# A change to a kernel

A Trainium2 kernel in Tile for eight cores. Each change is traced through the code before it is run; then its result is given, and at the end why.

## The inputs

From the reference program:

~~~python
D_MODEL = 1024
BATCH = 1
SEQ = 1024
DEPTH = 1
D_MIX = D_MODEL
GDN_HEADS = 4
GDN_HEAD_DIM = 128
GDN_WIDTH = GDN_HEADS * GDN_HEAD_DIM
POOL_WINDOWS = (2, 4, 8, 16)
POOL_GROUPS = len(POOL_WINDOWS)
POOL_WIDTH = D_MIX - GDN_WIDTH
POOL_GROUP_DIM = POOL_WIDTH // POOL_GROUPS
CONV_K = 4
CHUNK = 64
D_FF = ((8 * D_MODEL // 3 + 255) // 256) * 256
D_IN = 4 * GDN_WIDTH + 2 * GDN_HEADS + POOL_WIDTH
N_MOD = 9
EPS = 1e-6
kernel_name = "hybrid_gdn_pool_macaron_adaln"
_drawn_inputs = setup_float32
def setup_float32(seed: int = 0) -> dict:
    key = jax.random.key(0)
    ks = jax.random.split(key, 24)
    f32 = jnp.float32
    L, D = DEPTH, D_MODEL
    def nrm(k, shape, scale):
        return jax.random.normal(k, shape, f32) * scale
    def gain(k, shape):
        return 1.0 + 0.02 * jax.random.normal(k, shape, f32)
    dt = jnp.exp(jax.random.uniform(ks[11], (L, GDN_HEADS), f32, np.log(1e-3), np.log(1e-1)))
    return {
        "x": nrm(ks[0], (BATCH, SEQ, D), 1.0),
        "c": nrm(ks[1], (BATCH, D), 1.0),
        "w_ada": nrm(ks[2], (L, D, N_MOD * D), 0.5 * D ** -0.5),
        "b_ada": nrm(ks[3], (L, N_MOD * D), 0.01),
        "norm_ffn1": gain(ks[4], (L, D)),
        "ffn1_gate": nrm(ks[5], (L, D, D_FF), D ** -0.5),
        "ffn1_up": nrm(ks[6], (L, D, D_FF), D ** -0.5),
        "ffn1_down": nrm(ks[7], (L, D_FF, D), D_FF ** -0.5),
        "norm_mix": gain(ks[8], (L, D)),
        "w_in": nrm(ks[9], (L, D, D_IN), D ** -0.5),
        "conv_w": nrm(ks[10], (L, CONV_K, 3 * GDN_WIDTH), CONV_K ** -0.5),
        "a_log": jnp.log(jax.random.uniform(ks[12], (L, GDN_HEADS), f32, 1.0, 16.0)),
        "dt_bias": dt + jnp.log(-jnp.expm1(-dt)),
        "gdn_norm": gain(ks[13], (L, GDN_HEAD_DIM)),
        "pool_w": nrm(ks[14], (L, POOL_GROUPS, POOL_GROUP_DIM, POOL_GROUP_DIM), POOL_GROUP_DIM ** -0.5),
        "pool_scale": gain(ks[15], (L, POOL_WIDTH)),
        "w_out": nrm(ks[16], (L, D_MIX, D), D_MIX ** -0.5),
        "norm_ffn2": gain(ks[17], (L, D)),
        "ffn2_gate": nrm(ks[18], (L, D, D_FF), D ** -0.5),
        "ffn2_up": nrm(ks[19], (L, D, D_FF), D ** -0.5),
        "ffn2_down": nrm(ks[20], (L, D_FF, D), D_FF ** -0.5),
        "final_norm": gain(ks[21], (D,)),
    }
def setup_float32(seed=0):
    import zlib
    import numpy as np
    out = dict(_drawn_inputs(seed))
    spreads = {}
    factors = {'b_ada': 5.518,
     'norm_ffn1': 8.0,
     'norm_mix': 8.0,
     'a_log': 2.745,
     'gdn_norm': 38.744,
     'pool_scale': 28.714,
     'norm_ffn2': 40.699,
     'final_norm': 7.84}
    for name, (base, spread) in spreads.items():
        noise = np.random.default_rng([zlib.crc32(name.encode()), seed]).standard_normal(out[name].shape)
        drawn = base * np.exp(spread * noise) if base else spread * noise
        out[name] = __import__('jax').numpy.asarray(drawn.astype(out[name].dtype))
    for name, factor in factors.items():
        out[name] = (out[name] * factor).astype(out[name].dtype)
    return out
def setup_inputs():
    return {k: jnp.asarray(v).astype(jnp.bfloat16) for k, v in setup_float32(0).items()}
~~~

## The kernel

This version passes the check below. Parts that the changes do not touch are left out, as marked.

~~~python
import math
import concourse.bass as bass
from concourse import mybir
from concourse.libnrt import PhysicalAddress, get_dma_mask_from_physical, logical_to_physical_core_id
BF = mybir.dt.bfloat16
F32 = mybir.dt.float32
I32 = mybir.dt.int32
AF = mybir.ActivationFunctionType
ALU = mybir.AluOpType
AX = mybir.AxisListType
GROUPS = [list(range(8))]
ALL = ("core_a", "core_b", "hbm")
# ... lines 13 to 18 stand in the diff
KSTEPS = [[(3 * r + c, r) for r in range(7)] + ([(21, 7)] if c == 2 else []) for c in range(3)]
def input_shard_spec():
    return {"w_ada": (None, ALL, None), "c": (None, ALL)}
def kernel(tc, ins, outs):
    nc = tc.nc
    pid = nc.partition_id()
    with (
        tc.sbuf_pool(name="const", bufs=1) as cp,
        tc.sbuf_pool(name="big", bufs=1) as bp,
        tc.sbuf_pool(name="arena_w", bufs=1) as aw,
        tc.sbuf_pool(name="arena_p", bufs=1) as ap,
        tc.sbuf_pool(name="work", bufs=2) as wp,
# ... lines 31 to 33 left out
    ):
        _body(tc, nc, pid, ins, outs, cp, bp, aw, ap, wp, op, pp, pq)
def _body(tc, nc, pid, ins, outs, cp, bp, aw, ap, wp, op, pp, pq):
    def bank(name, dtype=F32):
        return pp.tile([128, 512 if dtype == F32 else 1024], dtype, tag="bank", name=name)
    def bank2(name, dtype=F32):
        return pq.tile([128, 512 if dtype == F32 else 1024], dtype, tag="bank2", name=name)
    def H(t, h):
        return t[:, h * 128:(h + 1) * 128]
    def pv(t, n):
        return t.rearrange("p (h t) -> p h t", h=n)
    def W(name, shape, dtype, offset):
        return aw.tile(shape, dtype, name=name, offset=offset)
    def P(name, shape, dtype, offset):
        return ap.tile(shape, dtype, name=name, offset=offset)
    def exchange(out, in_, **kw):
        with tc.collective(replica_groups=GROUPS, shared_outs=[out], sems=1) as cc:
            (recv,) = cc.sems
            inc = cc.remote_dma_broadcast_einops(out, in_, remote_sem=recv, **kw)
            cc.wait_inc(recv, inc, acquire=[out])
    def dep(later, earlier, sync=True):
        tc.add_manual_dep(later.ins, earlier.ins.name, mybir.DependencyInfo(
            mybir.DependencyClass.Sync if sync else mybir.DependencyClass.NoSync, mybir.DependencyReason.DATA), reason="order")
    tab = {"load": None, "users": []}
    def table(name):
        ld = nc.scalar.preload_act_table_set(name)
        for ins_ in tab["users"]:
            dep(ld, ins_, False)
        tab["load"], tab["users"] = ld, []
    def act_t(*a, **kw):
        ins_ = nc.scalar.activation(*a, **kw)
        dep(ins_, tab["load"], False)
        tab["users"].append(ins_)
        return ins_
    loads = []
    def load(out, in_, lag=3):
        ins_ = nc.sync.dma_start(out=out, in_=in_)
        if lag and len(loads) >= lag:
            dep(ins_, loads[-lag])
        loads.append(ins_)
        return ins_
# ... lines 75 to 81 stand in the diff
    nc.sync.dma_start(out=wadaA[:, 0:2048], in_=ins["w_ada"][0, :, 0:2048])
    load(xt[:, 2], xv[:, 2])
    load(xt[:, 3], xv[:, 3], 0)
# ... lines 85 to 97 stand in the diff
    nc.sync.dma_start(out=rowb[8:16, :], in_=ins["norm_ffn2"][0].rearrange("(a p) -> a p", p=128))
    nc.sync.dma_start(out=rowb[16:20, :], in_=ins["pool_scale"][0].rearrange("(a p) -> a p", p=128))
# ... lines 100 to 106 stand in the diff
    load(u1[:, 4:8], uv1[:, 4:8, bass.ds(off, 384)])
    xo = P("xo", [128, 1024], BF, 40448)
    load(xo[:], ins["x"][0, bass.ds(pid * 128, 128), :])
    xh = P("xh", [HL, 1024], BF, 42496)
    nc.sync.dma_start(out=xh[:], in_=ins["x"][0, bass.ds(hoff, HL), :])
    alog = cp.tile([128, 4], BF, name="alog")
    nc.sync.dma_start(out=alog[:], in_=ins["a_log"][0].partition_broadcast(128))
    dtb = cp.tile([128, 4], BF, name="dtb")
    nc.sync.dma_start(out=dtb[:], in_=ins["dt_bias"][0].partition_broadcast(128))
    load(wadaA[:, 2048:3584], ins["w_ada"][0, :, 2048:3584])
    load(wadaA[:, 3584:5120], ins["w_ada"][0, :, 3584:5120])
    wd1 = bp.tile([128, 22, 1024], BF, name="wd1", tag="wd")
    wdv = ins["ffn1_down"][0].rearrange("(g p) d -> p g d", p=128)
    for g in range(0, 22, 2):
        load(wd1[:, g:g + 2], wdv[:, g:g + 2])
    pw = bp.tile([128, 4, 128], BF, name="pw")
    load(pw[:], ins["pool_w"][0].rearrange("g i o -> i g o"))
    fnb = bp.tile([128, 1024], BF, name="fnb")
# ... lines 125 to 131 left out
    ident = cp.tile([128, 128], BF, name="ident")
# ... lines 133 to 135 left out
    epst = cp.tile([128, 1], F32, name="epst")
# ... lines 137 to 151 left out
    vec = cp.tile([128, 101], F32, name="vec")
    def modpart(lo, hi, nm, wada, base):
        n = hi - lo
        ps = bank("ps_mod" + nm)
# ... lines 156 to 161 left out
        exchange(every[:], part[:], repeat="R p f -> S p R f")
        return every, cpy
    def modsum(lo, hi, every):
        i1 = nc.vector.tensor_reduce(modc[:, lo:hi], every[:].rearrange("p r f -> p f r"), axis=AX.X, op=ALU.add)
        nc.vector.tensor_tensor(modc[:, lo:hi], modc[:, lo:hi], vec[:, lo:hi], op=ALU.add)
        return i1
    sc = cp.tile([128, 3, 8], F32, name="sc")
    def scales(i, m, v):
        nc.vector.tensor_scalar(sc[:, i], modc[:, m * 8:m * 8 + 8], 1.0, None, op0=ALU.add)
        return nc.vector.tensor_tensor(sc[:, i], sc[:, i], vec[:, v:v + 8], op=ALU.mult)
    def warm(n, after=None, bk=None):
        ps = (bk or bank)("warm")
        mm = after
        for _ in range(n):
            m1 = nc.tensor.matmul(ps[:, 0:256], lhsT=ones[:], rhs=wsrc[:], start=True, stop=True)
            if mm is not None:
# ... lines 178 to 210 stand in the diff
                    dep(i1, last["a"], False)
            else:
                i1 = nc.vector.scalar_tensor_tensor(junk[:], xt[:, i], 1.0, xt[:, i], op0=ALU.mult, op1=ALU.mult,
# ... lines 214 to 226 stand in the diff
        for k in range(8):
            ps = bank2("ps_tr", BF)
            for i in range(4):
                nc.tensor.transpose(ps[:, i * 128:(i + 1) * 128], xt[:, hf * 4 + i, k * 128:(k + 1) * 128], ident[:])
            dst = hT[:, k, hf * 512:(hf + 1) * 512]
            if k in (1, 4, 7):
                last["a"] = nc.scalar.activation(dst, ps[:, 0:512], AF.Identity, scale=sc[:, 0, k:k + 1], bias=modc[:, k:k + 1])
            else:
                last["v"] = nc.vector.tensor_scalar(dst, ps[:, 0:512], sc[:, 0, k:k + 1], modc[:, k:k + 1],
                                                    op0=ALU.mult, op1=ALU.add)
    norm_half(0)
    lastv = last["v"]
    def gate_up(gt, ut, rhs, width, nm, place, recvs):
# ... lines 240 to 242 left out
        def gate(c, hf):
            pgs[c] = bank("ps_g%d" % c)
# ... lines 245 to 269 left out
        for c in range(3):
            recvs.append(place("rc%s%d" % (nm, c), [128, 8, width], BF, 16384 + (3 + c) * 16 * width))
        with tc.collective(replica_groups=GROUPS, shared_outs=[r_[:] for r_ in recvs], sems=3) as cc:
            sems = cc.sems
            incs = []
            for c in range(3):
                gate(c, 1)
                up(c, 1)
                incs.append(cc.remote_dma_broadcast_einops(recvs[c][:], acts[c][:], remote_sem=sems[c],
                                                           rearrange="R p S f -> S p R f"))
                if c == 1:
                    cc.wait_inc(sems[0], incs[0], acquire=[recvs[0][:]])
            cc.wait_inc(sems[1], incs[1], acquire=[recvs[1][:]])
            cc.wait_inc(sems[2], incs[2], acquire=[recvs[2][:]])
    rc1 = []
    ffn1 = gate_up(g1, u1, lambda k, hf: hT[:, k, hf * 512:(hf + 1) * 512], TE, "1", P, rc1)
# ... lines 286 to 291 stand in the diff
    table("silu_and_others")
    trif = W("trif", [128, 128], F32, 1600)
    nc.gpsimd.memset(trif[:], 1.0)
    nc.gpsimd.affine_select(out=trif[:], in_=trif[:], compare_op=ALU.is_ge, fill=0.0, base=0,
                            pattern=[[1, 128]], channel_multiplier=-1)
    tri = cp.tile([128, 128], BF, name="tri")
    dep(nc.vector.tensor_copy(tri[:], trif[:]), lastv, False)
# ... lines 299 to 302 left out
    maskt = cp.tile([128, 128], F32, name="maskt")
    nc.gpsimd.memset(maskt[:], 0.0)
    nc.gpsimd.affine_select(out=maskt[:], in_=maskt[:], compare_op=ALU.is_ge, fill=-1e30, base=0,
                            pattern=[[1, 128]], channel_multiplier=-1)
    ii = W("ii", [128, 128], I32, 0)
    nc.gpsimd.iota(ii[:], pattern=[[0, 128]], base=0, channel_multiplier=1)
    jj = W("jj", [128, 128], I32, 512)
# ... lines 310 to 329 left out
    for g in range(4):
# ... lines 331 to 335 left out
        nc.vector.tensor_scalar(head, head, -1.0 / w, None, op0=ALU.add)
        nc.vector.tensor_scalar(head, head, flagn[:], 1.0 / w, op0=ALU.mult, op1=ALU.add)
    win = W("win", [128, 8, 2568], BF, 0)
    winv = ins["w_in"][0].rearrange("(k p) f -> p k f", p=128)
    for lo_, hi_ in ((2048, 2304), (512, 768), (768, 1024), (1024, 1280), (1280, 1536), (0, 256), (256, 512),
                     (1536, 1792), (1792, 2048), (2304, 2568)):
        for k in (0, 4):
            load(win[:, k:k + 4, lo_:hi_], winv[:, k:k + 4, lo_:hi_])
    next(ffn1)
    xoT = op.tile([128, 8, TE], BF, name="xoT")
    hm = cp.tile([128, 2, 8], F32, name="hm")
    everyb, _ = modpart(16, 40, "b", wadaA, 0)
# ... lines 348 to 354 stand in the diff
    for q in range(2):
        ps = bank2("ps_xo", BF)
        for k in range(4):
            nc.tensor.transpose(ps[:, k * 128:(k + 1) * 128], xo[:, (4 * q + k) * 128:(4 * q + k + 1) * 128], ident[:])
        nc.vector.tensor_copy(xoT[:, 4 * q:4 * q + 4, HL:TE], ps[:, 0:512].rearrange("p (k t) -> p k t", t=128))
    ps = bank2("ps_xh", BF)
    for k in range(8):
        nc.tensor.transpose(ps[:, k * HL:(k + 1) * HL], xh[:, k * 128:(k + 1) * 128], ident[0:HL, 0:HL])
    nc.vector.tensor_copy(xoT[:, :, 0:HL], ps[:, 0:8 * HL].rearrange("p (k t) -> p k t", t=HL))
    next(ffn1, None)
    table("natural_log_exp_and_others")
    JB = [(0, 3), (3, 6), (6, 8)]
    dps = [bank("ps_d%d" % b) for b in range(3)]
    for c in range(2):
        for n, (g, r) in enumerate(KSTEPS[c]):
            for b, (j0, j1) in enumerate(JB):
                for j in range(j0, j1):
                    nc.tensor.matmul(dps[b][:, (j - j0) * TE:(j - j0 + 1) * TE],
# ... lines 373 to 384 left out
    def norm_T(xT, w, si, shift, out, nm):
        ps = bank("ps_n" + nm)
        for j0, j1 in JB:
            sq = wp.tile([128, 3 * TE], BF, name="sqn")
            nc.scalar.activation(sq[:, 0:(j1 - j0) * w], xT[:, j0:j1].rearrange("p j t -> p (j t)"), AF.Square)
            for j in range(j0, j1):
                mm = nc.tensor.matmul(ps[:, 0:w], lhsT=ones[:], rhs=sq[:, (j - j0) * w:(j - j0 + 1) * w], start=j == 0, stop=j == 7)
# ... lines 392 to 411 left out
    h2T = op.tile([128, 8, TE], BF, name="h2T")
# ... lines 413 to 442 left out
    ps = bank2("ps_ba")
# ... lines 444 to 463 left out
    def project(ch, bk, ev=None):
        ps = bk("ps_pj%d" % ch)
        for m in range(2):
            for k in range(8):
                nc.tensor.matmul(ps[:, m * PRE:(m + 1) * PRE], lhsT=win[:, k, (ch + m) * 128:(ch + m + 1) * 128],
                                 rhs=h2T[:, k, TE - PRE:TE], start=(m == 0 and k == 0), stop=(m == 1 and k == 7))
        src = ps[:, 0:2 * PRE].rearrange("p (m t) -> p m t", t=PRE)
        nc.vector.tensor_scalar(pre[:, ch:ch + 2, 0:4], src[:, :, 0:4], flag[:], None, op0=ALU.mult)
        (ev or nc.scalar.copy)(pre[:, ch:ch + 2, 4:PRE], src[:, :, 4:PRE])
    def conv(ch, bk, dst, n):
        ps = bk("ps_cv%d" % ch)
        for h in range(n):
            for t in range(4):
                nc.tensor.matmul(H(ps, h), lhsT=diag[:, t * 12 + ch + h], rhs=pre[:, ch + h, t + 1:t + 129],
                                 start=(h == 0 and t == 0), stop=(h == n - 1 and t == 3))
        th = wp.tile([128, 512], F32, name="ri")
        act_t(th[:, 0:n * 128], ps[:, 0:n * 128], AF.Tanh, scale=0.5)
        nc.vector.scalar_tensor_tensor(dst, th[:, 0:n * 128], 1.0, ps[:, 0:n * 128], op0=ALU.add, op1=ALU.mult)
    kS = P("kS", [128, 512], BF, 24672)
    qS = P("qS", [128, 512], BF, 25696)
# ... lines 484 to 488 left out
    ps = bank2("ps_gc")
# ... lines 490 to 493 left out
    tt = cp.tile([128, 12], F32, name="tt")
# ... lines 495 to 499 left out
    pgc = bank2("ps_gcb")
# ... lines 501 to 505 left out
    Lm = P("Lm", [128, 7, 512], BF, 30208)
# ... lines 507 to 511 left out
    DT, Dn, psG = [None, None], [None, None], [None, None]
    idb = ident[:].unsqueeze(1).to_broadcast([128, 2, 128])
    for p in range(2):
        sq = wp.tile([128, 256], BF, name="sqk")
        nc.scalar.activation(sq[:], kS[:, p * 256:(p + 1) * 256], AF.Square)
        psG[p] = bank("ps_G")
        for m in range(2):
            nc.tensor.matmul(H(psG[p], m), lhsT=H(kS, 2 * p + m), rhs=H(kS, 2 * p + m), start=m == 0, stop=False)
        for m in range(2):
            nc.tensor.matmul(psG[p][:, 256 + m:257 + m], lhsT=H(sq, m), rhs=ones[:, 0:1], start=False, stop=m == 1)
        dn = wp.tile([128, 256], F32, name="dn")
        for m in range(2):
            h = 2 * p + m
            nc.vector.scalar_tensor_tensor(H(dn, m), H(pgc, h), tt[:, h:h + 1], maskn[:], op0=ALU.subtract, op1=ALU.add)
        act_t(decn[:, p * 256:(p + 1) * 256], dn[:], AF.Exp, scale=-1.0)
    for p in range(2):
        h2 = slice(2 * p, 2 * p + 2)
        nc.vector.tensor_scalar(ssk[:, h2], psG[p][:, 256:258], 4.0 * EPS, None, op0=ALU.add)
        nc.vector.reciprocal(rk2[:, h2], ssk[:, h2])
        nc.vector.tensor_tensor(brk2[:, h2], rk2[:, h2], beta[:, h2], op=ALU.mult)
# ... lines 532 to 538 stand in the diff
        for m in range(2):
            nc.tensor.transpose(H(ps, m), H(Lm[:, 0], 2 * p + m), ident[:])
        Dn[p] = wp.tile([128, 256], BF, name="Dn%d" % p)
# ... lines 542 to 573 stand in the diff
        src = wadaB1[:, j * 128:(j + 1) * 128] if j < 16 else wadaB2[:, (j - 16) * 128:(j - 15) * 128]
        nc.tensor.matmul(ps[:, j:j + 1], lhsT=src, rhs=cs[:], start=True, stop=True)
    partc = cp.tile([128, n], F32, name="partc")
    nc.vector.tensor_copy(partc[:], ps[:, 0:n])
    everyc = cp.tile([128, 8, n], F32, name="everyc")
    exchange(everyc[:], partc[:], repeat="R p f -> S p R f")
    modsum(40, 72, everyc)
    scales(2, 7, 88)
    pT = P("pT", [128, 4, TE], F32, 27744)
    for q in range(2):
        ps = bank2("ps_p")
        for m in range(2):
            for k in range(8):
                col = 2056 + (2 * q + m) * 128
                nc.tensor.matmul(ps[:, m * TE:(m + 1) * TE], lhsT=win[:, k, col:col + 128],
                                 rhs=h2T[:, k, :], start=(m == 0 and k == 0), stop=(m == 1 and k == 7))
        nc.scalar.copy(pT[:, 2 * q:2 * q + 2, :], ps[:, 0:2 * TE].rearrange("p (m t) -> p m t", t=TE))
# ... lines 591 to 595 left out
    lo = 0
    pooled = wp.tile([128, 512], F32, name="ri")[:].rearrange("p (g t) -> p g t", t=128)
# ... lines 598 to 607 left out
    ps = bank2("ps_kn", BF)
    for h in range(4):
        nc.tensor.transpose(H(ps, h), H(kS, h), ident[:])
    for h in range(4):
        nc.vector.tensor_scalar(kd[:, h], H(ps, h), et[:, 8 + h:9 + h], None, op0=ALU.mult)
        nc.scalar.activation(ruw[:, h, 128:256], H(ps, h), AF.Identity, scale=bege[:, h:h + 1])
    rka = cp.tile([128, 4], F32, name="rka")
    rkb = cp.tile([128, 4], F32, name="rkb")
    nc.vector.tensor_scalar(rka[:].bitcast(I32), ssk[:].bitcast(I32), -0.5, float(0x5F3759DF), op0=ALU.mult, op1=ALU.add)
    for _ in range(3):
        nc.vector.tensor_tensor(rkb[:], rka[:], rka[:], op=ALU.mult)
        nc.vector.scalar_tensor_tensor(rkb[:], rkb[:], -0.5, ssk[:], op0=ALU.mult, op1=ALU.mult)
        nc.vector.scalar_tensor_tensor(rka[:], rkb[:], 1.5, rka[:], op0=ALU.add, op1=ALU.mult)
    nc.vector.scalar_tensor_tensor(rka[:], rka[:], 0.5, beta[:], op0=ALU.mult, op1=ALU.mult)
    for p in range(2):
        project(8 + 2 * p, bank2)
    conv(8, bank2, vS[:], 4)
    ps = bank2("ps_vn", BF)
    for h in range(4):
        nc.tensor.transpose(H(ps, h), H(vS, h), ident[:])
    for h in range(4):
        nc.scalar.activation(ruw[:, h, 0:128], H(ps, h), AF.Identity, scale=rka[:, h:h + 1])
# ... lines 630 to 667 stand in the diff
    cc = cm.__enter__()
    sem1, sem2 = cc.sems
    u = op.tile([128, 4, 128], BF, name="u")
    wn = op.tile([128, 4, 128], BF, name="wn")
    send1 = op.tile([128, 8, 192], BF, name="send1")
    s1v = send1[:].rearrange("p (h t) c -> p h t c", t=2)
    for p in range(2):
        h2 = slice(2 * p, 2 * p + 2)
        ps = bank("ps_uw")
        for m in range(2):
            nc.tensor.matmul(ps[:, m * 256:(m + 1) * 256], lhsT=H(DT[p], m), rhs=ruw[:, 2 * p + m], start=m == 0, stop=m == 1)
        pw_ = ps[:].rearrange("p (m c) -> p m c", c=256)
        nc.vector.tensor_scalar(wn[:, h2], pw_[:, :, 128:256], -1.0, None, op0=ALU.mult)
        nc.scalar.copy(u[:, h2], pw_[:, :, 0:128])
        ps = bank("ps_AB")
        for m in range(2):
            nc.tensor.matmul(H(ps, m), lhsT=ident[:], rhs=cdi[:, 2 * p + m], start=m == 0, stop=False)
        for m in range(2):
            nc.tensor.matmul(H(ps, m), lhsT=wn[:, 2 * p + m], rhs=kd[:, 2 * p + m], start=False, stop=False)
        for m in range(2):
            lastab = nc.tensor.matmul(H(ps, 2 + m), lhsT=kd[:, 2 * p + m], rhs=u[:, 2 * p + m], start=False, stop=m == 1)
        nc.scalar.copy(s1v[:, h2, 0, 0:128], pv(ps[:, 0:256], 2))
        nc.vector.tensor_copy(s1v[:, h2, 1, 0:128], pv(ps[:, 0:256], 2))
# ... lines 691 to 696 stand in the diff
        dep(mm, lastab, False)
# ... lines 698 to 712 stand in the diff
                w_half(m, b)
# ... lines 714 to 739 stand in the diff
    nc.vector.memset(epsq[:], 512.0 * EPS * EPS)
    og = wp.tile([128, 512], F32, name="ri")
    for p in range(2):
        pp_ = slice(p * 256, (p + 1) * 256)
        pso = bank("ps_o")
        for m in range(2):
            dep(nc.tensor.matmul(H(pso, m), lhsT=u[:, 2 * p + m], rhs=H(inT, 2 * p + m), start=m == 0, stop=False), prev, False)
        for m in range(2):
            h = 2 * p + m
            nc.tensor.matmul(H(pso, m), lhsT=recv2[:, 2 * h:2 * h + 2].rearrange("p a b -> p (a b)"), rhs=H(qp, h),
                             start=False, stop=m == 1)
        sq = wp.tile([128, 256], BF, name="sqk")
        nc.scalar.activation(sq[:], pso[:, 0:256], AF.Square)
        ps = bank("ps_on")
        nc.tensor.matmul(ps[:, 0:256], lhsT=ones[:], rhs=sqq[:, pp_], start=True, stop=False)
        laston = nc.tensor.matmul(ps[:, 0:256], lhsT=ones[:], rhs=sq[:], start=False, stop=True)
        ro = wp.tile([128, 256], F32, name="dn")
        act_t(ro[:], ps[:, 0:256], AF.Ln, scale=1.0 / 128, bias=epsq[:])
# ... lines 758 to 764 stand in the diff
    warm(12, laston)
    w_out((0, 1))
    x2T = P("x2T", [128, 8, 128], F32, 16384)
    for b in range(2):
        for j in range(4):
            for m in (2, 3):
                nc.tensor.matmul(H(wps[b], j), lhsT=wo[:, m, (4 * b + j) * 128:(4 * b + j + 1) * 128], rhs=mix[:, m],
                                 start=False, stop=(j == 3 and m == 3))
        for j in range(4):
            d = 4 * b + j
            if d in (1, 4, 6):
                t_ = P("x2s%d" % d, [128, 128], F32, 23552 + 512 * d)
                nc.scalar.activation(t_[:], H(wps[b], j), AF.Identity, scale=modc[:, 40 + d:41 + d])
                nc.gpsimd.tensor_tensor(x2T[:, d], t_[:], x1T[:, d, HL:TE], op=ALU.add)
            else:
                nc.vector.scalar_tensor_tensor(x2T[:, d], H(wps[b], j), modc[:, 40 + d:41 + d], x1T[:, d, HL:TE],
                                               op0=ALU.mult, op1=ALU.add)
# ... lines 782 to 784 left out
    for q in range(2):
        ps = bank("ps_x2")
        for k in range(4):
            mm = nc.tensor.transpose(H(ps, k), x2T[:, 4 * q + k], identf[:])
            dep(mm, last["nm"], False)
        dep(nc.scalar.copy(x2n[:, q * 512:(q + 1) * 512], ps[:]), last["na"], False)
    hinc = [cc.remote_dma_broadcast_einops(hall[q][:], h3[:, 4 * q:4 * q + 4].rearrange("p k t -> p (k t)"),
                                           remote_sem=cc.sems[q], repeat="R p f -> S p R f") for q in range(2)]
    for q in range(2):
        cc.wait_inc(cc.sems[q], hinc[q], acquire=[hall[q][:]])
# ... lines 795 to 799 left out
    for nm, wt, bk in (("g", gl, bank), ("u", ul, bank2)):
        for b, n in ((0, 4), (1, 2)):
            ps = lps[nm, b] = bk("ps_l" + nm)
            for m in range(n):
                for k in range(8):
                    i_ = 4 * b + m
                    mm = nc.tensor.matmul(H(ps, m), lhsT=wt[:, k, i_ * 128:(i_ + 1) * 128], rhs=h3[:, k],
                                          start=(m == 0 and k == 0), stop=(m == n - 1 and k == 7))
                    nmm += 1
                    if nmm == 48:
                        gatemm = mm
    for b, n in ((0, 4), (1, 2)):
        sg = wp.tile([128, 512], BF, name="sg")
        act_t(sg[:, 0:n * 128], lps["g", b][:, 0:n * 128], AF.Silu)
# ... lines 814 to 816 left out
    m8d = P("m8d", [128, 8, 128], BF, 26624)
    for k in range(8):
        dep(nc.vector.tensor_scalar(m8d[:, k], ident[:], hm[:, 1, k:k + 1], None, op0=ALU.mult), last["nv"], False)
    m8b = P("m8b", [128, 1024], F32, 28672)
    for q in range(2):
        ps = bank("ps_m8")
        nc.tensor.matmul(ps[:], lhsT=ones[:], rhs=m8d[:, 4 * q:4 * q + 4].rearrange("p k t -> p (k t)"),
                         start=True, stop=True)
        nc.vector.tensor_copy(m8b[:, q * 512:(q + 1) * 512], ps[:])
    wdb = W("wdb", [128, 12, 1024], BF, 16384)
    for n, g in enumerate([8, 10, 12, 14, 1, 3, 5, 7, 9, 11, 13, 15]):
        wrow[g] = wdb[:, n]
        ld = load(wdb[:, n], wdv2[:, g])
# ... lines 830 to 841 stand in the diff
    for c in range(2):
        for hf in range(2):
            pg, pu = bank("ps_g"), bank2("ps_u")
            for ps, wt in ((pg, g2), (pu, u2)):
                for k in range(8):
                    nc.tensor.matmul(ps[:], lhsT=wt[:, k, c * 128:(c + 1) * 128], rhs=hv[k // 4][:, 4 * hf:4 * hf + 4, k % 4, :],
                                     start=k == 0, stop=k == 7)
            sg = wp.tile([128, 512], BF, name="sg")
            act_t(sg[:], pg[:], AF.Silu)
            nc.vector.tensor_tensor(act2[c][:, 4 * hf:4 * hf + 4].rearrange("p s t -> p (s t)"), sg[:], pu[:], op=ALU.mult)
        incs.append(cc.remote_dma_broadcast_einops(rc2[c][:], act2[c][:], remote_sem=sems[c], rearrange="R p S f -> S p R f"))
    for c in range(2):
        cc.wait_inc(sems[c], incs[c], acquire=[rc2[c][:]])
    table("natural_log_exp_and_others")
    def route(arm, src, dst):
        base = arm.logical - arm.logical % 8
        a, b = (logical_to_physical_core_id(base + r, arm.node_id_4) for r in (src, dst))
        return PhysicalAddress.from_phys(b, node_id=arm.node_id_4), get_dma_mask_from_physical(a, b)
    def to_rank0(dst, src, sem):
        for arm in tc.SwitchCoreId([mybir.EngineType.Pool]):
            me = arm.logical % 8
            if me:
                to, mask = route(arm, me, 0)
                cc.remote_dma(dst(me), src, remote_sem=sem, pid=to.pnc, routing_id=to.rid, dma_engine_mask=mask)
# ... lines 866 to 872 stand in the diff
    for q, a in ((0, 0), (1, 0), (0, 1), (1, 1), (2, 0), (2, 1), (3, 0), (3, 1)):
        qs = slice(COLS[q], COLS[q + 1])
        wq = COLS[q + 1] - COLS[q]
        yq = yps[q][:, 0:wq]
        st = (st0, st1)[a]
        for n, (lt, g) in enumerate(st):
            mm = nc.tensor.matmul(yq, lhsT=lt, rhs=wrow[g][:, qs], start=(a == 0 and n == 0), stop=(a == 1 and n == 7))
            if n == 0 and prev is not None:
                dep(mm, prev, False)
        prev = mm
        if a == 0:
            continue
        nc.vector.tensor_tensor(x3[:, qs], yq, m8b[:, qs], op=ALU.mult)
        nc.vector.tensor_tensor(x3[:, qs], x3[:, qs], x2n[:, qs], op=ALU.add)
# ... lines 887 to 908 stand in the diff
~~~

## The check

Each version is built for the chip and then run in the instruction-level simulator with its race detector on. The run must end, and the outputs must be finite and agree with the reference within bounds. A version can fail by a data race, a semaphore race, a deadlock, NaN or inf, wrong values, a read of memory that it has not written, or a refusal by the build. The simulator fills memory that was never written with NaN and refuses most reads of bytes that still belong to an earlier tile. Tile gives a tile its slot at its first write; tiles of one tag take their slots in the order in which the code first writes them, while other ready work may be reordered; a deadlock over slots is found when the kernel is built.

## Change 1, to the kernel above

~~~diff
--- before.py
+++ after.py
@@ -13,6 +13,8 @@
 EPS = 1e-6
 HL = 16
 TE = 128 + HL
+OW = 1026
+SENDS = ((0, 640), (640, 896), (896, OW))
 COLS = [0, 320, 640, 896, 1024]
 DIAGS = [t * 12 + b + h for b in (4, 8, 0) for h in range(4) for t in range(4)]
 PRE = 132
@@ -75,7 +77,7 @@
     table("natural_log_exp_and_others")
     c_sb = cp.tile([128, 1], BF, name="c_sb")
     nc.sync.dma_start(out=c_sb[:], in_=ins["c"][:].rearrange("o p -> p o"))
-    xt = bp.tile([128, 8, 1024], BF, name="xt", tag="xt")
+    xt = bp.tile([128, 8 * OW], BF, name="xt", tag="xt")[:, 0:8192].rearrange("p (i d) -> p i d", d=1024)
     xv = ins["x"][0].rearrange("(i p) d -> p i d", p=128)
     load(xt[:, 0:2], xv[:, 0:2])
     wadaA = P("wadaA", [128, 5120], BF, 30208)
@@ -85,13 +87,6 @@
     rowa = cp.tile([128, 128], BF, name="rowa")
     nc.sync.dma_start(out=rowa[0:72, :], in_=ins["b_ada"][0].rearrange("(a p) -> a p", p=128))
     nc.sync.dma_start(out=rowa[72:80, :], in_=ins["norm_ffn1"][0].rearrange("(a p) -> a p", p=128))
-    off = nc.s_assert_within(pid * 384 - ((pid + 1) // 8) * 256, 0, 2432, skip_runtime_bounds_check_because="pid is in 0..7")
-    hoff = nc.s_assert_within(pid * 128 - HL + ((8 - pid) // 8) * HL, 0, 1008, skip_runtime_bounds_check_because="pid is in 0..7")
-    gv1 = ins["ffn1_gate"][0].rearrange("(k p) f -> p k f", p=128)
-    uv1 = ins["ffn1_up"][0].rearrange("(k p) f -> p k f", p=128)
-    g1 = bp.tile([128, 8, 384], BF, name="g1", tag="gw")
-    u1 = bp.tile([128, 8, 384], BF, name="u1", tag="uw")
-    load(g1[:, 0:4], gv1[:, 0:4, bass.ds(off, 384)], 0)
     rowb = cp.tile([32, 128], BF, name="rowb")
     nc.vector.memset(rowb[:], 0.0)
     nc.sync.dma_start(out=rowb[0:8, :], in_=ins["norm_mix"][0].rearrange("(a p) -> a p", p=128))
@@ -100,7 +95,13 @@
     nc.sync.dma_start(out=rowb[20:21, :], in_=ins["gdn_norm"][:])
     crow = cp.tile([48, 128], BF, name="crow")
     nc.sync.dma_start(out=crow[:], in_=ins["conv_w"][0].rearrange("t (c p) -> (t c) p", p=128))
-    early = [load(g1[:, 4:8], gv1[:, 4:8, bass.ds(off, 384)], 0)]
+    off = nc.s_assert_within(pid * 384 - ((pid + 1) // 8) * 256, 0, 2432, skip_runtime_bounds_check_because="pid is in 0..7")
+    hoff = nc.s_assert_within(pid * 128 - HL + ((8 - pid) // 8) * HL, 0, 1008, skip_runtime_bounds_check_because="pid is in 0..7")
+    gv1 = ins["ffn1_gate"][0].rearrange("(k p) f -> p k f", p=128)
+    uv1 = ins["ffn1_up"][0].rearrange("(k p) f -> p k f", p=128)
+    g1 = bp.tile([128, 8, 384], BF, name="g1", tag="gw")
+    u1 = bp.tile([128, 8, 384], BF, name="u1", tag="uw")
+    early = [load(g1[:, q:q + 4], gv1[:, q:q + 4, bass.ds(off, 384)], 0) for q in (0, 4)]
     load(xt[:, 4:6], xv[:, 4:6])
     load(xt[:, 6:8], xv[:, 6:8])
     load(u1[:, 0:4], uv1[:, 0:4, bass.ds(off, 384)])
@@ -178,33 +179,26 @@
                 dep(m1, mm, False)
             mm = m1
         return mm
-    warm(26)
+    warm(22)
     everya, cpya = modpart(0, 16, "a", wadaA, 0)
-    dep(early[0], cpya)
+    for ld in early:
+        dep(ld, cpya)
     pst = bank("ps_rows", BF)
     nc.tensor.transpose(pst[:, 0:80], rowa[0:80, :], ident[0:80, 0:80])
     nc.vector.tensor_copy(vec[:, 0:80], pst[:, 0:80])
-    pst = bank("ps_rowb", BF)
-    nc.tensor.transpose(pst[:, 0:21], rowb[0:21, :], ident[0:21, 0:21])
-    nc.vector.tensor_copy(vec[:, 80:101], pst[:, 0:21])
-    pst = bank("ps_crow", BF)
-    nc.tensor.transpose(pst[:, 0:48], crow[:], ident[0:48, 0:48])
-    cw = cp.tile([128, 48], F32, name="cw")
-    nc.vector.tensor_copy(cw[:], pst[:, 0:48])
     ss = cp.tile([128, 8], F32, name="ss")
-    sh3 = cp.tile([128, 2], F32, name="sh3")
+    sh3 = cp.tile([128, 2, 2], F32, name="sh3")
     rs = cp.tile([128, 8], F32, name="rs")
     hT = P("hT", [128, 8, 1024], BF, 0)
     last = {}
     def norm_half(hf):
-        s4 = slice(hf * 4, hf * 4 + 4)
         for i in range(hf * 4, hf * 4 + 4):
             junk = W("junk%d" % i, [128, 1024], BF, 4096 + 2048 * (i % 4))
-            if i == 3:
-                nc.scalar.activation(junk[:, 0:512], xt[:, i, 0:512], AF.Square, accum_out=sh3[:, 0:1])
+            if hf == 0 and i >= 2:
+                nc.scalar.activation(junk[:, 0:512], xt[:, i, 0:512], AF.Square, accum_out=sh3[:, i - 2, 0:1])
                 nc.vector.scalar_tensor_tensor(junk[:, 512:1024], xt[:, i, 512:1024], 1.0, xt[:, i, 512:1024],
-                                               op0=ALU.mult, op1=ALU.mult, accum_out=sh3[:, 1:2])
-                nc.vector.tensor_tensor(ss[:, 3:4], sh3[:, 0:1], sh3[:, 1:2], op=ALU.add)
+                                               op0=ALU.mult, op1=ALU.mult, accum_out=sh3[:, i - 2, 1:2])
+                nc.vector.tensor_tensor(ss[:, i:i + 1], sh3[:, i - 2, 0:1], sh3[:, i - 2, 1:2], op=ALU.add)
             elif i % 2 == 0:
                 i1 = nc.scalar.activation(junk[:], xt[:, i], AF.Square, accum_out=ss[:, i:i + 1])
                 if hf == 1:
@@ -214,13 +208,13 @@
                                                     accum_out=ss[:, i:i + 1])
                 if hf == 1:
                     dep(i1, last["v"], False)
-        act_t(rs[:, s4], ss[:, s4], AF.Ln, scale=1.0 / 1024, bias=epst[:])
-        act_t(rs[:, s4], rs[:, s4], AF.Exp, scale=-0.5)
-        for i in range(hf * 4, hf * 4 + 4):
-            if hf == 0 and i % 2:
-                nc.scalar.activation(xt[:, i], xt[:, i], AF.Copy, scale=rs[:, i:i + 1])
-            else:
-                nc.vector.tensor_scalar(xt[:, i], xt[:, i], rs[:, i:i + 1], None, op0=ALU.mult)
+            grp = {0: {1: (0, 2), 2: (2, 3), 3: (3, 4)}, 1: {7: (4, 8)}}[hf].get(i)
+            if grp:
+                gs = slice(*grp)
+                act_t(rs[:, gs], ss[:, gs], AF.Ln, scale=1.0 / 1024, bias=epst[:])
+                act_t(rs[:, gs], rs[:, gs], AF.Exp, scale=-0.5)
+                for n in range(*grp):
+                    nc.vector.tensor_scalar(xt[:, n], xt[:, n], rs[:, n:n + 1], None, op0=ALU.mult)
         if hf == 0:
             modsum(0, 16, everya)
             scales(0, 1, 72)
@@ -286,6 +280,13 @@
     next(ffn1)
     norm_half(1)
     lastv = last["v"]
+    pst = bank("ps_rowb", BF)
+    nc.tensor.transpose(pst[:, 0:21], rowb[0:21, :], ident[0:21, 0:21])
+    nc.vector.tensor_copy(vec[:, 80:101], pst[:, 0:21])
+    pst = bank("ps_crow", BF)
+    nc.tensor.transpose(pst[:, 0:48], crow[:], ident[0:48, 0:48])
+    cw = cp.tile([128, 48], F32, name="cw")
+    nc.vector.tensor_copy(cw[:], pst[:, 0:48])
     nega = cp.tile([128, 4], F32, name="nega")
     dep(act_t(nega[:], alog[:], AF.Exp), last["a"], False)
     nc.vector.tensor_scalar(nega[:], nega[:], -1.0, None, op0=ALU.mult)
@@ -348,7 +349,7 @@
     modsum(16, 40, everyb)
     scales(1, 4, 80)
     nc.vector.tensor_scalar(hm[:, 0], modc[:, 16:24], 0.5, None, op0=ALU.mult)
-    dw = bp.tile([128, 8192], BF, name="dw", tag="xt")
+    dw = bp.tile([128, 8 * OW], BF, name="dw", tag="xt")
     diag = dw[:, 0:6144].rearrange("p (t c) -> p t c", c=128)
     for n, t in enumerate(DIAGS):
         (nc.vector if n % 4 == 0 else nc.gpsimd).tensor_scalar(diag[:, t], ident[:], cw[:, t:t + 1], 0.0, op0=ALU.mult, op1=ALU.add)
@@ -532,7 +533,7 @@
         for m in range(2):
             h = 2 * p + m
             nc.vector.scalar_tensor_tensor(H(M, h), H(psG[p], m), brk2[:, h:h + 1], H(decn, h), op0=ALU.mult, op1=ALU.mult)
-        for b in range(3):
+        for b in range(1):
             nc.vector.tensor_tensor(pv(Lm[:, b, p * 256:(p + 1) * 256], 2), pv(M[:, p * 256:(p + 1) * 256], 2),
                                     lmask[:, b].unsqueeze(1).to_broadcast([128, 2, 128]), op=ALU.mult)
         ps = bank("ps_L0", BF)
@@ -542,32 +543,40 @@
         nc.vector.tensor_tensor(pv(Dn[p][:], 2), idb, pv(Lm[:, 0, p * 256:(p + 1) * 256], 2), op=ALU.subtract)
         DT[p] = wp.tile([128, 256], BF, name="DT%d" % p)
         nc.vector.tensor_tensor(pv(DT[p][:], 2), idb, pv(ps[:, 0:256], 2), op=ALU.subtract)
-    for b in range(3, 7):
+    for b in range(1, 7):
         for p in range(2):
             lastl = nc.gpsimd.tensor_tensor(pv(Lm[:, b, p * 256:(p + 1) * 256], 2), pv(M[:, p * 256:(p + 1) * 256], 2),
                                     lmask[:, b].unsqueeze(1).to_broadcast([128, 2, 128]), op=ALU.mult)
+    chain = [None]
+    def seq(mm):
+        if chain[0] is not None:
+            dep(mm, chain[0], False)
+        chain[0] = mm
     for b in range(1, 7):
+        psy = []
         for p in range(2):
             ps = bank("ps_Y")
             for m in range(2):
-                nc.tensor.matmul(H(ps, m), lhsT=H(Lm[:, b], 2 * p + m), rhs=H(DT[p], m), start=m == 0, stop=m == 1)
+                seq(nc.tensor.matmul(H(ps, m), lhsT=H(Lm[:, b], 2 * p + m), rhs=H(DT[p], m), start=m == 0, stop=m == 1))
+            psy.append(ps)
+        for p in range(2):
             pd = bank("ps_D")
             if b < 6:
                 for m in range(2):
                     nc.tensor.matmul(H(pd, 2 + m), lhsT=ident[:], rhs=H(Dn[p], m), start=m == 0, stop=False)
             Y = wp.tile([128, 256], BF, name="Y%d" % p)
-            nc.scalar.activation(Y[:], ps[:, 0:256], AF.Copy, scale=-1.0)
+            nc.scalar.activation(Y[:], psy[p][:, 0:256], AF.Copy, scale=-1.0)
             for m in range(2):
-                nc.tensor.matmul(H(pd, m), lhsT=H(Dn[p], m), rhs=H(Y, m), start=(b == 6 and m == 0), stop=(b == 6 and m == 1))
+                seq(nc.tensor.matmul(H(pd, m), lhsT=H(Dn[p], m), rhs=H(Y, m), start=(b == 6 and m == 0), stop=(b == 6 and m == 1)))
             if b < 6:
                 for m in range(2):
-                    nc.tensor.matmul(H(pd, 2 + m), lhsT=H(Y, m), rhs=H(Dn[p], m), start=False, stop=m == 1)
+                    seq(nc.tensor.matmul(H(pd, 2 + m), lhsT=H(Y, m), rhs=H(Dn[p], m), start=False, stop=m == 1))
             old = DT[p]
             DT[p] = wp.tile([128, 256], BF, name="DT%d" % p)
             nc.vector.tensor_tensor(DT[p][:], pd[:, 0:256], old[:], op=ALU.add)
             if b < 6:
                 Dn[p] = wp.tile([128, 256], BF, name="Dn%d" % p)
-                nc.scalar.copy(Dn[p][:], pd[:, 256:512])
+                (nc.scalar.copy if p == 0 else nc.vector.tensor_copy)(Dn[p][:], pd[:, 256:512])
     n = 32
     ps = bank2("ps_modc")
     for j in range(n):
@@ -630,38 +639,6 @@
     cdi = P("cdi", [128, 4, 128], BF, 23648)
     for h in range(4):
         nc.gpsimd.tensor_scalar(cdi[:, h], ident[:], et[:, 4 + h:5 + h], 0.0, op0=ALU.mult, op1=ALU.add)
-    for p in range(2):
-        project(2 * p, bank2)
-    conv(0, bank2, qS[:], 4)
-    zg = P("zg", [128, 512], BF, 19552)
-    ps = bank2("ps_z")
-    for m in range(4):
-        for k in range(8):
-            nc.tensor.matmul(H(ps, m), lhsT=win[:, k, 1536 + m * 128:1536 + (m + 1) * 128],
-                             rhs=h2T[:, k, HL:TE], start=(m == 0 and k == 0), stop=(m == 3 and k == 7))
-    th = wp.tile([128, 512], F32, name="ri")
-    act_t(th[:], ps[:], AF.Tanh, scale=0.5)
-    nc.vector.scalar_tensor_tensor(zg[:], th[:], 1.0, ps[:], op0=ALU.add, op1=ALU.mult)
-    gcol = cp.tile([128, 1], F32, name="gcol")
-    nc.vector.tensor_scalar(gcol[:], vec[:, 100:101], 0.5, None, op0=ALU.mult)
-    dect = P("dect", [128, 512], BF, 22624)
-    for p in range(2):
-        dn = wp.tile([128, 256], F32, name="dn")
-        for m in range(2):
-            h = 2 * p + m
-            nc.vector.scalar_tensor_tensor(H(dn, m), H(pgc, h), tt[:, h:h + 1], maskt[:], op0=ALU.subtract, op1=ALU.add)
-        act_t(dect[:, p * 256:(p + 1) * 256], dn[:], AF.Exp)
-    egcb = P("egcb", [128, 512], BF, 20576)
-    act_t(egcb[:], pgc[:], AF.Exp)
-    qdT = W("qdT", [128, 512], BF, 2048)
-    nc.vector.tensor_tensor(qdT[:], qS[:], egcb[:], op=ALU.mult)
-    ps = bank2("ps_KQ")
-    for h in range(4):
-        nc.tensor.matmul(H(ps, h), lhsT=H(kS, h), rhs=H(qS, h), start=h == 0, stop=h == 3)
-    inT = W("inT", [128, 512], BF, 4096)
-    nc.vector.tensor_tensor(inT[:], ps[:], dect[:], op=ALU.mult)
-    sqq = W("sqq", [128, 512], BF, 5120)
-    nc.scalar.activation(sqq[:], qS[:], AF.Square, scale=0.128)
     recv1 = P("recv1", [128, 8, 192], BF, 41472)
     recv2 = P("recv2", [128, 8, 64], BF, 44544)
     cm = tc.collective(replica_groups=GROUPS, shared_outs=[recv1[:], recv2[:]], sems=2)
@@ -691,6 +668,20 @@
         (nc.scalar.copy if p == 0 else nc.vector.tensor_copy)(
             send1[:, 4 * p:4 * p + 4, 128:192], ps[:, 256:512].rearrange("p (s v) -> p s v", v=64))
     inc1 = cc.remote_dma_broadcast_einops(recv1[:], send1[:], remote_sem=sem1, rearrange="R p S f -> S p R f")
+    for p in range(2):
+        project(2 * p, bank2)
+    conv(0, bank2, qS[:], 4)
+    dect = P("dect", [128, 512], BF, 22624)
+    for p in range(2):
+        dn = wp.tile([128, 256], F32, name="dn")
+        for m in range(2):
+            h = 2 * p + m
+            nc.vector.scalar_tensor_tensor(H(dn, m), H(pgc, h), tt[:, h:h + 1], maskt[:], op0=ALU.subtract, op1=ALU.add)
+        act_t(dect[:, p * 256:(p + 1) * 256], dn[:], AF.Exp)
+    egcb = P("egcb", [128, 512], BF, 20576)
+    act_t(egcb[:], pgc[:], AF.Exp)
+    qdT = P("qdT", [128, 512], BF, 21600)
+    nc.vector.tensor_tensor(qdT[:], qS[:], egcb[:], op=ALU.mult)
     ps = bank2("ps_pw")
     for g in range(4):
         mm = nc.tensor.matmul(H(ps, g), lhsT=pw[:, g], rhs=pld[:, g], start=g == 0, stop=g == 3)
@@ -698,15 +689,16 @@
     mix = op.tile([128, 8, 128], BF, name="mix")
     for g in range(4):
         nc.scalar.activation(mix[:, 4 + g], H(ps, g), AF.Identity, scale=vec[:, 96 + g:97 + g])
-    psq = bank2("ps_Q")
+    ps = bank2("ps_KQ")
     for h in range(4):
-        nc.tensor.matmul(H(psq, h), lhsT=ident[:], rhs=H(qdT, h), start=h == 0, stop=False)
-    for h in range(4):
-        nc.tensor.matmul(H(psq, h), lhsT=wn[:, h], rhs=H(inT, h), start=False, stop=h == 3)
-    qp = W("qp", [128, 512], BF, 6144)
-    nc.scalar.copy(qp[:], psq[:])
-    table("natural_log_exp_and_others")
-    wps = [bank2("ps_w0"), bank2("ps_w1")]
+        nc.tensor.matmul(H(ps, h), lhsT=H(kS, h), rhs=H(qS, h), start=h == 0, stop=h == 3)
+    inT = P("inT", [128, 512], BF, 37376)
+    nc.vector.tensor_tensor(inT[:], ps[:], dect[:], op=ALU.mult)
+    sqq = P("sqq", [128, 512], BF, 27744)
+    nc.scalar.activation(sqq[:], qS[:], AF.Square, scale=0.128)
+    gcol = cp.tile([128, 1], F32, name="gcol")
+    nc.vector.tensor_scalar(gcol[:], vec[:, 100:101], 0.5, None, op0=ALU.mult)
+    wps = []
     def w_out(ms):
         for m in ms:
             for b in range(2):
@@ -714,26 +706,60 @@
     def w_half(m, b, after=None):
         for j in range(4):
             mm = nc.tensor.matmul(H(wps[b], j), lhsT=wo[:, m, (4 * b + j) * 128:(4 * b + j + 1) * 128], rhs=mix[:, m],
-                                  start=(j == 0 and m == 4), stop=False)
+                                  start=(j == 0 and m == (5, 4)[b]), stop=False)
             if after is not None:
                 dep(mm, after, False)
                 after = mm
         return mm
-    pool_part = [(m, b) for m in (4, 5, 6, 7) for b in range(2)]
-    for m, b in pool_part[:2]:
-        prev = w_half(m, b)
-    S = W("S", [128, 8, 64], BF, 10240)
+    zg = P("zg", [128, 512], BF, 19552)
+    pz = bank2("ps_z")
+    psq = bank2("ps_Q")
+    qp = P("qp", [128, 512], BF, 28768)
+    def z_part(m, after):
+        for k in range(8):
+            mm = nc.tensor.matmul(H(pz, m), lhsT=win[:, k, 1536 + m * 128:1536 + (m + 1) * 128],
+                                  rhs=h2T[:, k, HL:TE], start=(m == 0 and k == 0), stop=(m == 3 and k == 7))
+            dep(mm, after, False)
+            after = mm
+        if m == 3:
+            th = wp.tile([128, 512], F32, name="ri")
+            act_t(th[:], pz[:], AF.Tanh, scale=0.5)
+            nc.vector.scalar_tensor_tensor(zg[:], th[:], 1.0, pz[:], op0=ALU.add, op1=ALU.mult)
+        return after
+    def q_part(after):
+        for h in range(4):
+            mm = nc.tensor.matmul(H(psq, h), lhsT=ident[:], rhs=H(qdT, h), start=h == 0, stop=False)
+            dep(mm, after, False)
+            after = mm
+        for h in range(4):
+            mm = nc.tensor.matmul(H(psq, h), lhsT=wn[:, h], rhs=H(inT, h), start=False, stop=h == 3)
+            dep(mm, after, False)
+            after = mm
+        nc.scalar.copy(qp[:], psq[:])
+        table("natural_log_exp_and_others")
+        return after
+    prev = None
+    S = P("S", [128, 8, 64], BF, 30208)
     nc.vector.memset(S[:, 0], 0.0)
     cc.wait_inc(sem1, inc1, acquire=[recv1[:]])
     nc.gpsimd.tensor_copy(S[:, 1], recv1[:, 0, 128:192])
     for c in range(1, 7):
         ps = bank("ps_S")
-        dep(nc.tensor.matmul(ps[:, 0:64], lhsT=ident[:], rhs=recv1[:, c, 128:192], start=True, stop=False), prev, False)
+        mm = nc.tensor.matmul(ps[:, 0:64], lhsT=ident[:], rhs=recv1[:, c, 128:192], start=True, stop=False)
+        if prev is not None:
+            dep(mm, prev, False)
         lasts = nc.tensor.matmul(ps[:, 0:64], lhsT=recv1[:, c, 0:128], rhs=recv1[:, 0, 128:192] if c == 1 else S[:, c], start=False, stop=True)
         nc.vector.tensor_copy(S[:, c + 1], ps[:, 0:64])
-        prev = w_half(*pool_part[1 + c], lasts)
+        if c <= 4:
+            prev = z_part(c - 1, lasts)
+        elif c == 5:
+            prev = q_part(lasts)
+        else:
+            wps.extend([bank2("ps_w0"), bank2("ps_w1")])
+            prev = w_half(4, 0, w_half(5, 0, lasts))
     inc2 = cc.remote_dma_broadcast_einops(recv2[:], S[:], remote_sem=sem2, rearrange="R p S f -> S p R f")
-    prev = warm(8, prev)
+    for m, b in ((6, 0), (7, 0), (4, 1), (5, 1), (6, 1), (7, 1)):
+        prev = w_half(m, b, prev)
     cc.wait_inc(sem2, inc2, acquire=[recv2[:]])
     cm.__exit__(None, None, None)
     epsq = cp.tile([128, 1], F32, name="epsq")
@@ -758,7 +784,7 @@
         act_t(ro[:], ro[:], AF.Exp, scale=-0.5)
         nc.vector.scalar_tensor_tensor(og[:, pp_], pso[:, 0:256], gcol[:], zg[:, pp_], op0=ALU.mult, op1=ALU.mult)
         nc.vector.tensor_tensor(mix[:, 2 * p:2 * p + 2].rearrange("p h t -> p (h t)"), og[:, pp_], ro[:], op=ALU.mult)
-    oall = bp.tile([128, 8, 1024], BF, name="oall", tag="xt")
+    oall = bp.tile([128, 8 * OW], BF, name="oall", tag="xt")[:].rearrange("p (r d) -> p r d", d=OW)
     hall = [W("hall%d" % q, [128, 8, 512], BF, 8192 * q) for q in range(2)]
     cm = tc.collective(replica_groups=GROUPS, shared_outs=[hall[0][:], hall[1][:]], sems=2)
     cc = cm.__enter__()
@@ -830,12 +856,10 @@
         if n < 3:
             dep(ld, gatemm)
     hv = [h_[:].rearrange("p r (k t) -> p r k t", t=128) for h_ in hall]
-    dep(nc.gpsimd.memset(oall[:].rearrange("p r d -> p (r d)").bitcast(F32), 0.0), gatemm)
-    rfall = cp.tile([128, 8], F32, name="rfall")
-    nc.gpsimd.memset(rfall[:], 0.0)
+    dep(nc.gpsimd.memset(oall.rearrange("p r d -> p (r d)").bitcast(F32), 0.0), gatemm)
     act2 = [P("act2%d" % c, [128, 8, 128], BF, 32768 + 2048 * c) for c in range(2)]
     rc2 = [P("rc2%d" % c, [128, 8, 128], BF, 36864 + 2048 * c) for c in range(2)]
-    cm = tc.collective(replica_groups=GROUPS, shared_outs=[rc2[0][:], rc2[1][:], oall[:], rfall[:]], sems=3)
+    cm = tc.collective(replica_groups=GROUPS, shared_outs=[rc2[0][:], rc2[1][:], oall], sems=3)
     cc = cm.__enter__()
     sems = cc.sems
     incs = []
@@ -866,7 +890,7 @@
     yps = [bank("ps_y%d" % q) for q in range(4)]
     s2 = cp.tile([128, 4], F32, name="s2")
     x3 = P("x3", [128, 1024], F32, 8192)
-    x3g = P("x3g", [128, 1024], BF, 12288)
+    x3g = P("x3g", [128, OW], BF, 12288)
     st0 = [(actl[:, i_], 16 + i_) for i_ in range(6)] + [(rc2[0][:, r], 2 * r) for r in range(8)]
     st1 = [(rc2[1][:, r], 2 * r + 1) for r in range(8)]
     prev = None
@@ -887,22 +911,21 @@
         junk = bank2("junk2")
         nc.scalar.activation(junk[:, 0:wq], x3[:, qs], AF.Square, accum_out=s2[:, q:q + 1])
         nc.vector.tensor_tensor(x3g[:, qs], x3[:, qs], fnb[:, qs], op=ALU.mult)
-    rf = cp.tile([128, 1], F32, name="rf")
-    nc.vector.tensor_reduce(rf[:], s2[:], axis=AX.X, op=ALU.add)
-    act_t(rf[:], rf[:], AF.Ln, scale=1.0 / 1024, bias=epst[:])
-    act_t(rf[:], rf[:], AF.Exp, scale=-0.5)
-    for q in range(4):
-        to_rank0(lambda me: oall[:, me, COLS[q]:COLS[q + 1]], x3g[:, COLS[q]:COLS[q + 1]], sems[2])
-    to_rank0(lambda me: rfall[:, me:me + 1], rf[:], sems[2])
+    rf = x3g[:, 1024:OW].bitcast(F32)
+    nc.vector.tensor_reduce(rf, s2[:], axis=AX.X, op=ALU.add)
+    act_t(rf, rf, AF.Ln, scale=1.0 / 1024, bias=epst[:])
+    act_t(rf, rf, AF.Exp, scale=-0.5)
+    for lo, hi in SENDS:
+        to_rank0(lambda me: oall[:, me, lo:hi].bitcast(F32), x3g[:, lo:hi].bitcast(F32), sems[2])
     for arm in tc.SwitchCoreId([mybir.EngineType.Pool]):
         if arm.logical % 8 == 0:
-            total = 5 * sum(bin(route(arm, r, 0)[1]).count("1") for r in range(1, 8))
-            cc.wait_inc(sems[2], total, acquire=[oall[:], rfall[:]])
+            total = len(SENDS) * sum(bin(route(arm, r, 0)[1]).count("1") for r in range(1, 8))
+            cc.wait_inc(sems[2], total, acquire=[oall])
     cm.__exit__(None, None, None)
     ov = outs[0][0].rearrange("(r p) d -> p r d", p=128)
     fo = P("fo", [128, 8, 1024], BF, 16384)
-    nc.vector.tensor_scalar(fo[:, 0], x3g[:], rf[:], None, op0=ALU.mult)
+    nc.vector.tensor_scalar(fo[:, 0], x3g[:, 0:1024], rf, None, op0=ALU.mult)
     nc.sync.dma_start(out=ov[:, 0], in_=fo[:, 0])
     for r in range(1, 8):
-        nc.vector.tensor_scalar(fo[:, r], oall[:, r], rfall[:, r:r + 1], None, op0=ALU.mult)
+        nc.vector.tensor_scalar(fo[:, r], oall[:, r, 0:1024], oall[:, r, 1024:OW].bitcast(F32), None, op0=ALU.mult)
         nc.sync.dma_start(out=ov[:, r], in_=fo[:, r])
~~~

### Trace

1. The hunks, in order.
- `OW = 1026` and a three-entry `SENDS` are new.
- `xt` becomes a view of an `8 * OW` tile. `dw` and `oall`, of the same tag, grow too.
- Both `g1` loads go into `early` and are held behind `cpya`.
- `warm(22)`; the `rowb` and `crow` transposes move after `norm_half(1)` (tag `bank`). `sh3` becomes [128,2,2], and Ln/Exp run per group.
- `Lm` slices 1 and 2 go to GpSimd. The doubling loop takes two `ps_Y`, then two `ps_D`, under `seq`.
- The q, z, dect, KQ and sqq work moves after `inc1`. `qdT`, `inT`, `sqq`, `qp` and `S` go from arena W to arena P. `wps` is made late.
- `rf` moves into the last two columns of `x3g`; `rfall` goes; five sends become three.

2. Loads. Can holding both halves of `g1` close a cycle on the sync queue? The `loads` tail is xt2, xt3, g0, g1. `xt[:, 4:6]` waits for xt3, `xt[:, 6:8]` for g0, `u1[:, 0:4]` for g1, and g0 and g1 for `cpya`. `cpya` comes from `modpart(0, 16)`, which takes `wadaA[:, 0:2048]` and `c`, both issued earlier in the code. `rowb` and `crow` are also ahead. Nothing `cpya` is shown to use sits behind g1, so the queue drains.

3. Norm. For `hf=0`: i=0 on ScalarE and i=1 on VectorE fill `ss[:, 0:2]`, then group (0,2) runs. i=2 writes `sh3[:, 0, 0:1]` and `sh3[:, 0, 1:2]`, whose sum goes to `ss[:, 2:3]`, group (2,3). i=3 uses `sh3[:, 1]`, group (3,4). For `hf=1`, i=4..7 fill `ss[:, 4:8]` and group (4,8) follows at i=7. Each `rs` column is written before its scaling, and all eight rows are scaled once.

4. Moved transposes. `scales(0, 1, 72)` reads `vec[:, 72:80]`, still written early. The first reads of 80 and above shown are `scales(1, 4, 80)`, 88, 96 and 100, all after the move; `cw` is first read by `diag`. Could `ps_rowb` starve for a `bank` slot while the generator holds gate tiles? `pgs` has at most three, and `yps` keeps four `bank` tiles live at the end of the passing kernel, so at least one slot is spare. Each row tile is freed by its own copy.

5. Doubling loop. `bank` order for b=1: Y0, Y1, D0, D1. With four slots all fit. The next Y0 takes the first slot after the ScalarE copy into `Y0`, which needs no later tile. For b<6 the identity matmul on `H(pd, 2)` carries `start`, clearing the whole bank's bits; the Trainium skill's PSUM page says a later matmul without `first_mm` overwrites where the bit is clear, so `H(pd, 0)` starts clean. Can `seq`, which omits the identity matmuls, let `H(pd, 0)` go first? It reads `Y`, produced after psy; the identity needs only `Dn`, already needed by the same product, and is traced first on the same bank. At b=6 the start sits on `H(pd, 0)`. `Dn` and `DT` hold old and new in two slots. The `Dn[1]` copy is a legal VectorE PSUM read.

6. Lm. b=0 on VectorE for both p feeds `ps_L0`; b=1..6 on GpSimd, with SBUF operands `M` and `lmask`. All seven slices are written before their reads.

7. Arena moves. `win` takes 8·2568·2 = 41088 bytes of W, and now z reads it late; this is why W offsets could not stay. Lines 630 to 739 show no remaining W write before `z_part(3)`; `hall` comes later. In P: egcb 20576–21600, qdT 21600–22624, dect 22624–23648, cdi 23648–24672: adjacent. sqq 27744–28768 and qp 28768–29792 lie on `pT` (27744–30048). S 30208–31232 lies on `Lm` (30208–37376), and inT starts at 37376. `pT` feeds pooled and `Lm` feeds the loop, both earlier in code. Next users: m8d 26624–28672, m8b 28672–32768, rc2 from 36864, all after the last reads of sqq, qp, S and inT. Unseen P tiles between cannot be checked, but no printed later read belongs to an overlapped tile.

8. The S loop. c=1: `prev` is None and guarded; `S[:, 2]` is written; `z_part(0)` opens the `pz` bank with `start`. c=4: m=3 closes it, then Tanh and `zg`. c=5: `q_part` reads `qdT`, `wn` and `inT`, all written above, copies to `qp`, and calls `table` once, after the Tanh and Exp users. c=6: w0 and w1 are made, and `w_half(5, 0)` then `w_half(4, 0)` run. Is the start right? `(5, 4)[0]` is 5, so bank 0 starts with m=5; then 4, 6, 7. Bank 1 starts with 4, then 5, 6, 7. Each gets one start and each m once.

9. bank2 slots. First writes run KQ, z, Q, w0, w1. KQ is freed by inT, z by zg, Q by qp; none waits for w0 or w1. `pgc` is freed by egcb before KQ. Even two slots would serve this stretch. The nosync edges follow code order, so by themselves they form no cycle.

10. The tail. Row pitch is 2052 bytes, a multiple of four; column 1024 of row r is element 1026r+1024, even. The SBUF alignment rule in the Trainium skill is met. Send edges 0, 640, 896, 1026 are even, giving 320, 128 and 65 fp32. Sends cover every column, including `rf`, written by the reduce, Ln and Exp before the third send. The old five sends matched the factor 5; three now match `len(SENDS)`. The memset covers 8208 bf16, that is 4104 fp32, so cores other than rank 0 read zeros. `rf` is fp32 through the bitcast, so the reduce output stays fp32.

11. Does x3g's growth touch a neighbour? It ends at 14340 instead of 14336. x2n likely does not start there, since 4096 bytes would run into x2T (16384), whose data it takes through `ps_x2`. Another tile there read only by the matmuls would merely delay x3g, since the four `yps` chains do not wait for it.

12. Space: 8·1026·2 is 16416, 32 bytes more; `rfall` (32) and `rf` (4) go, `sh3` adds 8. Growth is small.

13. No fault followed from any step. The riskiest new access is the late read of `win` by `z_part`, closed by `P("qdT", [128, 512], BF, 21600)` and its fellow moves out of W. The forecast is a pass, with residual doubt over unprinted P tiles and slot counts.

Verdict before the run: it passes the check (chance of passing: 77 in 100).

### Result

The version passed the check.

## Why change 1 passed

A near version deadlocked:

~~~text
concourse.bass_interp.DeadlockException: Deadlock detected!
Tile S_1723 (needed by I-1724, InstMemset from kernel.py::743) is waiting for a slot of tag 'offset=10240 bytes=1024 bufs=1 align_bytes=32' of pool 'arena_w' (bufs=1); live tiles on the bytes of that tag's free slots: win_504.
Tile sqq_1715 (needed by I-1716, InstActivation from kernel.py::698) is waiting for a slot of tag 'offset=5120 bytes=1024 bufs=1 align_bytes=32' of pool 'arena_w' (bufs=1); live tiles on the bytes of that tag's free slots: win_504.
[cut]
~~~

From that version to this one:

~~~diff
--- before.py
+++ after.py
@@ -681,5 +681,5 @@
     egcb = P("egcb", [128, 512], BF, 20576)
     act_t(egcb[:], pgc[:], AF.Exp)
-    qdT = W("qdT", [128, 512], BF, 2048)
+    qdT = P("qdT", [128, 512], BF, 21600)
     nc.vector.tensor_tensor(qdT[:], qS[:], egcb[:], op=ALU.mult)
     ps = bank2("ps_pw")
@@ -693,7 +693,7 @@
     for h in range(4):
         nc.tensor.matmul(H(ps, h), lhsT=H(kS, h), rhs=H(qS, h), start=h == 0, stop=h == 3)
-    inT = W("inT", [128, 512], BF, 4096)
+    inT = P("inT", [128, 512], BF, 37376)
     nc.vector.tensor_tensor(inT[:], ps[:], dect[:], op=ALU.mult)
-    sqq = W("sqq", [128, 512], BF, 5120)
+    sqq = P("sqq", [128, 512], BF, 27744)
     nc.scalar.activation(sqq[:], qS[:], AF.Square, scale=0.128)
     gcol = cp.tile([128, 1], F32, name="gcol")
@@ -715,5 +715,5 @@
     pz = bank2("ps_z")
     psq = bank2("ps_Q")
-    qp = W("qp", [128, 512], BF, 6144)
+    qp = P("qp", [128, 512], BF, 28768)
     def z_part(m, after):
         for k in range(8):
@@ -740,5 +740,5 @@
         return after
     prev = None
-    S = W("S", [128, 8, 64], BF, 10240)
+    S = P("S", [128, 8, 64], BF, 30208)
     nc.vector.memset(S[:, 0], 0.0)
     cc.wait_inc(sem1, inc1, acquire=[recv1[:]])
@@ -917,5 +917,5 @@
     act_t(rf, rf, AF.Exp, scale=-0.5)
     for lo, hi in SENDS:
-        to_rank0(lambda me: oall[:, me, lo:hi], x3g[:, lo:hi], sems[2])
+        to_rank0(lambda me: oall[:, me, lo:hi].bitcast(F32), x3g[:, lo:hi].bitcast(F32), sems[2])
     for arm in tc.SwitchCoreId([mybir.EngineType.Pool]):
         if arm.logical % 8 == 0:
~~~

The easiest place to break was memory in `arena_w`. `win` is `[128, 8, 2568]` bf16 at offset 0, so it holds bytes 0 to 41088. The change moves the z product behind the exchange: `z_part` reads `win[:, k, 1536 + m * 128:...]` inside the S loop. `win` therefore stays live where `qdT`, `inT`, `sqq` and `S` are first written; `qp` is first written only after the last `z_part`.

The near version still placed all five in W. Its message says `S_1723` (offset 10240) and `sqq_1715` (offset 5120) wait for slots whose bytes belong to live `win_504`. `S` cannot be written until `win` is released. `win` is released only after the last `z_part`, at `c` = 4. The first matmul of each `z_part` follows the `lasts` of its turn through `dep(mm, after, False)`, and from `c` = 2 on `lasts` reads `S[:, c]`. That closes the cycle for `S`; the rest of the message is cut.

The rule comes from the message and the checker: a tile gets its slot at its first write, once the tiles written earlier on those bytes are released. `S = P("S", [128, 8, 64], BF, 30208)` breaks the cycle for `S`, and it and the four sibling moves close no new one that the print shows, since no printed line reads the P tiles shown beneath them (`pT`, `Lm`, and the older `wadaA` and `rc1` tiles) after these first writes. The near version also differs in the `.bitcast(F32)` on the sends; its message says nothing of that.

The trace in hindsight. The forecast was right. Step 7 decided it: "`win` takes 8·2568·2 = 41088 bytes of W, and now z reads it late; this is why W offsets could not stay". The near run confirms it for `S`, and its ranges recount correctly.

Step 2 is right where it says "`xt[:, 6:8]` for g0, `u1[:, 0:4]` for g1". After `xt[:, 4:6]` is appended, lag 3 gives g0 for `xt[:, 6:8]` and g1 for `u1[:, 0:4]` because the list begins xt0, xt2, xt3, g0, g1.

Step 4 is false where it says that `yps` "keeps four `bank` tiles live". A tile takes its slot at its first write, and the loop finishes `q` = 0 and `q` = 1 before it starts `q` = 2, so it needs only two of these tiles at once and does not show a spare slot. The count of four in step 5 is not shown by the printed lines either.

Steps 4, 7, 9 and 11 leaned partly on left-out lines: slot counts, unseen P tiles and the place and size of `x2n`. The pass settles those doubts for the simulator; nothing was run on a chip.

To carry over. When a change moves reads of a large fixed-offset tile later, list every tile that the code first writes on its bytes after it and check that none must be first written before those reads can run.
